# A change to a kernel

A Trainium2 kernel in raw Bass. Each change is traced through the code before it is run; then its result is given, and at the end why.

## The inputs

From the reference program:

~~~python
D_MODEL = 2048
BATCH = 1
SEQ = 256
DEPTH = 1
HEAD_DIM = 128
N_MIX_HEADS = D_MODEL // HEAD_DIM
NSA_HEADS = N_MIX_HEADS // 2
NSA_KV_GROUPS = 2
NSA_HPG = NSA_HEADS // NSA_KV_GROUPS
NSA_CMP_STRIDE = 16
NSA_CMP_LEN = 2 * NSA_CMP_STRIDE
NSA_SEL_BLOCK = 64
NSA_TOPN = 16
NSA_WINDOW = 512
NSA_FORCE_BONUS = 1.0e4
MOBA_HEADS = N_MIX_HEADS - NSA_HEADS
MOBA_BLOCK = 256
MOBA_TOPK = 3
Q_BLK = 64
MEM_LEN = 256
XA_HEADS = 4
XA_DIM = 128
PEER_HEADS = 8
PEER_NKEYS = 128
PEER_NEXPERTS = PEER_NKEYS * PEER_NKEYS
PEER_QDIM = 256
PEER_TOPK = 16
PEER_TOK_BLK = 128
DN_ALPHA = (2 * DEPTH) ** 0.25
DN_BETA = (8 * DEPTH) ** -0.25
LN_EPS = 1e-5
NSA_Q_COLS = NSA_HEADS * HEAD_DIM
NSA_KV_COLS = NSA_KV_GROUPS * HEAD_DIM
NSA_GATE_COLS = NSA_HEADS * 3
MOBA_COLS = MOBA_HEADS * HEAD_DIM
IN_SPLITS = [NSA_Q_COLS] + [NSA_KV_COLS] * 6 + [NSA_GATE_COLS] + [MOBA_COLS] * 3
IN_COLS = sum(IN_SPLITS)
kernel_name = 'nsa_moba_peer_deepnorm_hybrid'
def setup_inputs(seed: int = 0) -> dict:
    key = jax.random.key(seed)
    ks = jax.random.split(key, 24)
    nrm = lambda k, shape, s: jax.random.normal(k, shape, jnp.float32) * s
    L = DEPTH
    return {
        'x': nrm(ks[0], (BATCH, SEQ, D_MODEL), 1.0),
        'mem': nrm(ks[1], (BATCH, MEM_LEN, D_MODEL), 1.0),
        'w_in': nrm(ks[2], (L, D_MODEL, IN_COLS), D_MODEL ** -0.5),
        'cmp_pe_k': nrm(ks[3], (L, NSA_CMP_LEN, HEAD_DIM), 0.1),
        'cmp_w1_k': nrm(ks[4], (L, NSA_CMP_LEN, HEAD_DIM, HEAD_DIM), (NSA_CMP_LEN * HEAD_DIM) ** -0.5),
        'cmp_w2_k': nrm(ks[5], (L, HEAD_DIM, HEAD_DIM), HEAD_DIM ** -0.5),
        'cmp_pe_v': nrm(ks[6], (L, NSA_CMP_LEN, HEAD_DIM), 0.1),
        'cmp_w1_v': nrm(ks[7], (L, NSA_CMP_LEN, HEAD_DIM, HEAD_DIM), (NSA_CMP_LEN * HEAD_DIM) ** -0.5),
        'cmp_w2_v': nrm(ks[8], (L, HEAD_DIM, HEAD_DIM), HEAD_DIM ** -0.5),
        'w_out': nrm(ks[9], (L, NSA_Q_COLS + MOBA_COLS, D_MODEL), DN_BETA * (NSA_Q_COLS + MOBA_COLS) ** -0.5),
        'ln1_g': 1.0 + nrm(ks[10], (L, D_MODEL), 0.01),
        'ln1_b': nrm(ks[11], (L, D_MODEL), 0.01),
        'xa_wq': nrm(ks[12], (L, D_MODEL, XA_HEADS * XA_DIM), D_MODEL ** -0.5),
        'xa_wkv': nrm(ks[13], (L, D_MODEL, 2 * XA_HEADS * XA_DIM), D_MODEL ** -0.5),
        'xa_wo': nrm(ks[14], (L, XA_HEADS * XA_DIM, D_MODEL), DN_BETA * (XA_HEADS * XA_DIM) ** -0.5),
        'ln2_g': 1.0 + nrm(ks[15], (L, D_MODEL), 0.01),
        'ln2_b': nrm(ks[16], (L, D_MODEL), 0.01),
        'peer_wq': nrm(ks[17], (L, D_MODEL, PEER_HEADS * PEER_QDIM), D_MODEL ** -0.5),
        'peer_subkeys': nrm(ks[18], (L, PEER_HEADS, 2, PEER_NKEYS, PEER_QDIM // 2), (PEER_QDIM // 2) ** -0.5),
        'peer_u': nrm(ks[19], (L, PEER_NEXPERTS, D_MODEL), D_MODEL ** -0.5),
        'peer_v': nrm(ks[20], (L, PEER_NEXPERTS, D_MODEL), DN_BETA),
        'ln3_g': 1.0 + nrm(ks[21], (L, D_MODEL), 0.01),
        'ln3_b': nrm(ks[22], (L, D_MODEL), 0.01),
    }
def setup_inputs(seed=0):
    import zlib
    import numpy as np
    out = dict(_drawn_inputs(seed))
    spreads = {}
    factors = {'cmp_pe_k': 7.832, 'ln3_g': 5.529, 'ln3_b': 5.651}
    for name, (base, spread) in spreads.items():
        noise = np.random.default_rng([zlib.crc32(name.encode()), seed]).standard_normal(out[name].shape)
        drawn = base * np.exp(spread * noise) if base else spread * noise
        out[name] = __import__('jax').numpy.asarray(drawn.astype(out[name].dtype))
    for name, factor in factors.items():
        out[name] = (out[name] * factor).astype(out[name].dtype)
    return out
~~~

## The kernel

This version passes the check below. Parts that the changes do not touch are left out, as marked.

~~~python
from contextlib import ExitStack
import concourse.bass as bass
from concourse import mybir
F32 = mybir.dt.float32
F32R = mybir.dt.float32r
U32 = mybir.dt.uint32
ALU = mybir.AluOpType
ACT = mybir.ActivationFunctionType
AX_X = mybir.AxisListType.X
P = 128
T = 256
TT = T // P
D = 2048
KO = D // P
NQ = D // 512
# ... lines 16 to 19 left out
XA_H = 4
# ... lines 21 to 37 left out
S_PQ = 77
# ... lines 39 to 47 left out
R = 4
# ... lines 49 to 55 left out
ND = 192
# ... lines 57 to 60 left out
N_NQ, N_GATE, N_MQK, N_XK, N_XQ, N_PQ, N_U = 8, 16, 17, 33, 37, 41, 57
# ... lines 62 to 66 left out
A_XO = A_H1 + XA_H
# ... lines 68 to 93 left out
def build(nc, a):
    with ExitStack() as ctx:
# ... lines 96 to 99 left out
        bank = [ctx.enter_context(nc.psum_tensor(f"bank{i}", [P, 512], F32)) for i in range(8)]
        with ExitStack() as c0:
            ring_raw = sb("ring_raw", [P, R, 2048], c=c0)
            ring_hi = sb("ring_hi", [P, R, 2048], F32R, c0)
            ring_lo = sb("ring_lo", [P, R, 2048], F32R, c0)
            act_split = sb("act_split", [P, KO, 2, T], F32R, c0)
# ... lines 106 to 115 left out
        ident = sb("ident", [P, P])
# ... lines 117 to 131 left out
        hres = sb("hres", [P, TT, D])
# ... lines 133 to 160 left out
        with ExitStack() as c1:
            gb = sb("gb", [P, 2, D], c=c1)
            mem_raw = sb("mem_raw", [P, KO, T], c=c1)
            xk = sb("xk", [P, XA_H, T], c=c1)
            with ExitStack() as c2:
                pq_first = sb("pq_first", [P, 2, 2048], F32R, c2)
# ... lines 167 to 182 left out
        h2T = sb("h2T", [P, KO, ND])
# ... lines 184 to 212 left out
        actT_hi, actT_lo = act_split[:, :, 0, :], act_split[:, :, 1, :]
# ... lines 214 to 243 left out
        landed = [sem(f"landed{r}") for r in range(R)]
# ... lines 245 to 247 left out
        hi_ready = sem("hi_ready")
        lo_ready = sem("lo_ready")
        slots_done = sem("slots_done")
# ... lines 251 to 260 left out
        dve_nb = sem("dve_nb")
# ... lines 262 to 267 left out
        act_hi = sem("act_hi")
        act_lo = sem("act_lo")
# ... lines 270 to 300 left out
        ln_ready = sem("ln_ready")
        ht_done = sem("ht_done")
# ... lines 303 to 341 left out
        h2_ready = sem("h2_ready")
# ... lines 343 to 355 left out
        def _(sp):
            for q in range(4):
                k, c = slice(4 * q, 4 * q + 4), slice(512 * q, 512 * q + 512)
                sp.dma_start(act_raw[:, k, :], a["xT"][:, k, :]).then_inc(x_landed[q], 16)
                for r in range(2):
                    sp.dma_start(ring_raw[:, r, c], a["stream"][r][:, c]).then_inc(first_landed[r][q], 16)
            for s in range(2, R):
                sp.dma_start(ring_raw[:, s, :], a["stream"][s]).then_inc(landed[s], 16)
            for s in range(R, S_U0):
                sp.wait_ge(lo_ready, s - R + 1)
                sp.dma_start(ring_raw[:, s % R, :], a["stream"][s]).then_inc(landed[s % R], 16)
# ... lines 367 to 371 left out
            sp.wait_ge(lo_ready, S_U0)
            for x in range(RP):
                if x == R:
                    sp.wait_ge(slots_done, S_U0)
# ... lines 376 to 394 left out
            for n, t in enumerate((1, 0)):
                for j in range(NQ):
                    sp.wait_ge(ln_ready, 16 + NQ * n + j + 1)
                    cols = slice(j * 512, (j + 1) * 512)
                    sp.dma_start(a["out"].rearrange("(t p) d -> p t d", p=P)[:, t, cols], hres[:, t, cols]).then_inc(stored, 16)
            sp.wait_ge(stored, 16 * TT * NQ)
        @block.gpsimd
        def _(pool):
            st = Steps(pool, pool_step)
            st.done(pool.memset(ident[:], 0.0))
# ... lines 405 to 410 left out
            st.done(pool.affine_select(out=ident[:], in_=ident[:], compare_op=ALU.not_equal, fill=1.0, base=0,
# ... lines 412 to 422 left out
            pool.wait_ge(act_lo, A_X)
            pool.dma_start(pe_raw[:], a["peT"]).then_inc(const_landed, 16)
            pool.dma_start(w2[:], a["w2"]).then_inc(const_landed, 16)
            for u in range(UNITS):
                pool.wait_ge(r_ready, u + 1)
                for t, (c0, c1) in enumerate(((0, P), (P, 384))):
                    pool.tensor_scalar(z[:, u % DEEP, c0:c1], z[:, u % DEEP, c0:c1], rr[:, u % DEEP, t:t + 1], None,
                                       ALU.mult).then_inc(p_ready, 1)
            pool.wait_ge(act_lo, A_MIX)
            pool.dma_start(hres[:], a["x"]).then_inc(res_landed, 16)
            pool.dma_start(mem_raw[:], a["memT"]).then_inc(mem_landed, 16)
            for k in range(2):
                if k:
# ... lines 436 to 441 stand in the diff
            pool.iota(iota_row[:], [[1, P]], base=0, channel_multiplier=0, allow_small_or_imprecise_dtypes=True).then_inc(consts, 1)
            pool.wait_ge(slots_done, S_U0)
            for half in range(2):
                pool.dma_start(hrow[half * NS:(half + 1) * NS, :], hres[NS:P, 1, :]).then_inc(hrow_landed, 16)
            pool.wait_ge(eix_ready, 1)
            for half in range(2):
                pool.dma_start(eidx[half * NS:(half + 1) * NS, :],
                               eix[NS:P, half * GATHERS:(half + 1) * GATHERS]).then_inc(eidx_landed, 16)
            pool.wait_ge(eidx_landed, 32)
            for n in range(2 * GATHERS):
                if n >= BUFS:
# ... lines 453 to 466 left out
        def _(pe):
            PASSES = ((0, 0), (0, 1), (1, 0))
            ring = (ring_hi, ring_lo)
            act = (actT_hi, actT_lo)
            def block_slot(s, n, lap=None, fresh=None, tiles=(0, KO)):
                if tiles[0] == 0 and s > 1:
                    pe.wait_ge(lo_ready, s + 1 if lap is None else lap + (s + 1))
                for k in range(*tiles):
                    if fresh and k % 4 == 0:
                        pe.wait_ge(act_lo, fresh[k // 4])
                    if s < 2 and k % 4 == 0:
                        if k < 12:
                            pe.wait_ge(first_lo, k // 2 + s + 1)
                        else:
                            pe.wait_ge(lo_ready, s + 1)
                    hi, lo = (pq_first[:, w] if s == S_PQ else ring[w][:, s % R] for w in range(2))
                    pe.matmul(bank[n % 2][:, :], hi[:, k * P:(k + 1) * P], act_split[:, k].rearrange("p c t -> p (c t)"),
                              start=(k == 0), stop=False, skip_group_check=True)
                    last = pe.matmul(bank[n % 2][:, 0:T], lo[:, k * P:(k + 1) * P], actT_hi[:, k, :], start=False,
                                     stop=(k == KO - 1), skip_group_check=True)
                if tiles[1] == KO:
                    last.then_inc(slots_done, 1)
            def row_slot(s, q, nq, outs, fresh=None):
                r = s % R
                pe.wait_ge(lo_ready, s + 1)
                if fresh:
                    pe.wait_ge(act_lo, fresh)
                for t in range(TT):
                    for j in range(4):
                        k = 4 * q + j
                        for n, (x, w) in enumerate(PASSES):
                            last = pe.matmul(outs[t][:, :], act[x][:, k, t * P:(t + 1) * P],
                                             ring[w][:, r, j * 512:(j + 1) * 512],
                                             start=(q == 0 and j == 0 and n == 0),
                                             stop=(q == nq - 1 and j == 3 and n == 2))
                last.then_inc(slots_done, 1)
            def pair(m):
                return bank[2 + 2 * (m % 2)], bank[3 + 2 * (m % 2)]
            for q in range(4):
                for n in range(2):
                    block_slot(S_KC + n, n, fresh=(1, 2, 3, 4) if n == 0 else None, tiles=(4 * q, 4 * q + 4))
            for n in range(2, 8):
                pe.wait_ge(tb_out, n - 1)
                block_slot(S_KC + n, n)
# ... lines 511 to 525 left out
            for b in range(NSA_H):
                pe.wait_ge(tb_out, N_NQ + b - 1)
                block_slot(S_NQ + b, N_NQ + b)
# ... lines 529 to 535 left out
            block_slot(S_GATE, N_GATE)
# ... lines 537 to 541 left out
            for t in range(TT):
                last = pe.transpose(bank[7][:, t * P:(t + 1) * P], gateT[:, t * P:(t + 1) * P], ident[:])
# ... lines 544 to 574 left out
            def turn(u):
# ... lines 576 to 578 left out
                for i in range(3):
                    last = pe.transpose(bank[6 + u % 2][:, i * P:(i + 1) * P], z[:, u % DEEP, i * P:(i + 1) * P], ident[:])
                last.then_inc(pt_done, 1)
            def weigh(u):
# ... lines 583 to 589 left out
                if kind == 0:
                    pe.matmul(out[:, 0:T], vcm[:, h, :], pcT[:], start=True, stop=False, skip_group_check=True)
                pe.wait_ge(pt_out, u + 1)
                pe.matmul(out[:, 0:T], vN[:, 0, vcol:vcol + P], pT[:, u % 2, 0:T], start=(kind == 2), stop=False,
                          skip_group_check=True)
                pe.matmul(out[:, P:T], vN[:, 1, vcol:vcol + P], pT[:, u % 2, T:384], start=False, stop=True,
                          skip_group_check=True).then_inc(pv_done, 1)
            done = 0
            def moba_blocks(upto):
                nonlocal done
                while done < min(upto, 2 * MOBA_H):
                    pe.wait_ge(tb_out, N_MQK + done - 1)
                    block_slot(S_MQK + done, N_MQK + done)
# ... lines 603 to 623 left out
            for j in range(NQ):
                if j >= 2:
                    pe.wait_ge(dve_nb, 2 * (j - 1))
                for q in range(4):
                    row_slot(S_WOUT + 4 * j + q, q, 4, pair(3 + j), fresh=A_X + HEAD_QUARTERS.index(q) + 1 if j == 0 else None)
            for b in range(XA_H):
                pe.wait_ge(tb_out, N_XK + b - 1)
                block_slot(S_XK + b, N_XK + b, fresh=[A_MIX + 1 + q for q in range(4)] if b == 0 else None)
            pe.wait_ge(dve_nb, 6)
            def turn_residual(kq, banks, ready):
                pe.wait_ge(ln_ready, ready)
                for t in range(TT):
                    for i in range(4):
                        k = 4 * kq + i
                        last = pe.transpose(bank[banks[t]][:, i * P:(i + 1) * P], hres[:, t, k * P:(k + 1) * P], ident[:])
                    last.then_inc(ht_done, 1)
            for q in range(4):
                row_slot(S_XV + q, q, 4, pair(7))
                if q == 0:
                    pe.wait_ge(dve_nb, 8)
                if q >= 2:
                    pe.wait_ge(act_lo, A_MEM + 2 * (q - 1))
                turn_residual(q, HT_BANKS[q % 2], 2 * (q + 1))
            def turn_weights(h):
# ... lines 648 to 650 left out
                for kb in range(2):
                    for t in range(TT):
                        c = kb * T + t * P
                        last = pe.transpose(bank[6 + h % 2][:, c:c + P], xp[:, h, t * T + kb * P:t * T + kb * P + P], ident[:])
# ... lines 655 to 661 left out
            for b in range(XA_H):
                pe.wait_ge(tb_out, N_XQ + b - 1)
                block_slot(S_XQ + b, N_XQ + b, fresh=[A_MEM + 2 * (q + 1) for q in range(4)] if b == 0 else None)
# ... lines 665 to 670 left out
            for h in range(XA_H):
# ... lines 672 to 674 left out
                if h >= 2:
                    pe.wait_ge(act_lo, A_H1 + h - 1)
                for kb in range(2):
                    last = pe.matmul(bank[h % 2][:, 0:T], xv[:, kb, h * HD:(h + 1) * HD], xpT[:, h % 2, kb * T:(kb + 1) * T],
                                     start=(kb == 0), stop=(kb == 1))
                last.then_inc(xo_done, 1)
            pe.wait_ge(act_lo, A_XO)
            for t in range(TT):
                for j in range(NQ):
                    r = (S_XO + j) % R
                    if t == 0:
                        pe.wait_ge(lo_ready, S_XO + j + 1)
                    for i in range(4):
                        for n, (x, w) in enumerate(PASSES):
                            last = pe.matmul(bank[XO_BANKS[t][j]][:, :], act[x][:, i, t * P:(t + 1) * P],
# ... lines 690 to 705 stand in the diff
            for t in range(TT):
                for b in range(16):
                    last = pe.matmul(bank[4 * t + b // 4][:, (b % 4) * P:(b % 4 + 1) * P], pq[:, b, t * P:(t + 1) * P],
                                     subk[:, b, :], start=True, stop=True)
                last.then_inc(key_psum, 1)
            pe.wait_ge(key_out, 4)
            pe.wait_ge(h2_ready, 8)
            def early_slot(k, tiles=(0, KO)):
                if tiles[0] == 0:
                    pe.wait_ge(tb_out, N_U + k - 1)
                    pe.wait_ge(x_part[k % RP], 16 * (k // RP + 1))
                for ko in range(*tiles):
                    last = pe.matmul(bank[(N_U + k) % 2][:, 0:ND], experts[:, k % RP, ko * P:(ko + 1) * P], h2T[:, ko, :],
                                     start=(ko == 0), stop=(ko == KO - 1))
                if tiles[1] == KO:
# ... lines 721 to 723 left out
            for t in range(TT):
                pe.wait_ge(pick_ready, t + 1)
                for c in range(3):
                    last = pe.transpose(bank[2 + t][:, c * P:(c + 1) * P], pick[:, t, c].rearrange("p h k -> p (h k)"), ident[:])
# ... lines 728 to 741 left out
            def split_products(c, hi, lo, whole, j, first, final, fresh=False):
                rest = bank[C_BANK + j]
                pe.matmul(whole[:, :], w_split[:, c, 0:P], hi, start=first, stop=False, skip_group_check=True)
                pe.matmul(whole[:, :], w_split[:, c, ND:ND + P], hi, start=False, stop=False, skip_group_check=True)
                pe.matmul(rest[:, :], w_split[:, c, ND + P:ND + 2 * P], hi, start=fresh, stop=False, skip_group_check=True)
                pe.matmul(whole[:, :], w_split[:, c, 0:P], lo, start=False, stop=final, skip_group_check=True)
                return pe.matmul(rest[0:ND - P, :], w_split[:, c, P:ND], lo, start=False, stop=final, skip_group_check=True)
            def rest_products(c, hi, lo, j):
                rest = bank[C_BANK + j]
                pe.matmul(rest[:, :], w_split[:, c, ND + P:ND + 2 * P], hi, start=False, stop=False, skip_group_check=True)
                return pe.matmul(rest[0:ND - P, :], w_split[:, c, P:ND], lo, start=False, stop=(c == 7), skip_group_check=True)
            def whole_products(c, hi, lo, whole, first, final):
                pe.matmul(whole[:, :], w_split[:, c, 0:P], hi, start=first, stop=False, skip_group_check=True)
                pe.matmul(whole[:, :], w_split[:, c, ND:ND + P], hi, start=False, stop=False, skip_group_check=True)
                return pe.matmul(whole[:, :], w_split[:, c, 0:P], lo, start=False, stop=final, skip_group_check=True)
            pe.wait_ge(idx_out, 2)
            for c in range(N_EARLY):
                pe.wait_ge(w_ready, c + 1)
                pe.wait_ge(split_lo, c + 1)
                hi, lo = split(c)
                final = c == N_EARLY - 1
                for j in V0_LAST if final else V0_FIRST:
# ... lines 764 to 767 left out
                    cols = slice(j * 512, (j + 1) * 512)
                    last = split_products(c % 8, hi[:, cols], lo[:, cols], bank[V0_BANKS[j]], j, c == 0, final, c == 0)
# ... lines 770 to 772 left out
            def folded(j):
                pe.wait_ge(c_out, j + 1)
                if j >= 2:
                    pe.wait_ge(dve_nb, 16 + j - 1)
                cols = slice(j * 512, (j + 1) * 512)
# ... lines 778 to 784 left out
            for g in range(EARLY_G, GROUPS_P):
                for i in range(8):
# ... lines 787 to 793 left out
                    if i < U_SPLIT:
# ... lines 795 to 798 left out
                        hi, lo = split(m)
                        for ko in range(KO):
                            w = slice(ko * P, (ko + 1) * P)
                            pe.matmul(b[:, 0:2 * ND], hi[:, w], h2_split[:, ko].rearrange("p c t -> p (c t)"), start=(ko == 0),
                                      stop=False, skip_group_check=True)
                            last = pe.matmul(b[:, 0:ND], lo[:, w], h2_split[:, ko, 0, :], start=False, stop=(ko == KO - 1),
                                             skip_group_check=True)
                        last.then_inc(split_used, 1)
                    else:
                        tile, landing, count = raw_slot(2 * N_EARLY + PER_G * (g - EARLY_G) + i)
                        pe.wait_ge(landing, 16 * count)
                        for ko in range(KO):
                            last = pe.matmul(b[:, 0:ND], tile[:, ko * P:(ko + 1) * P], h2T[:, ko, :], start=(ko == 0),
                                             stop=(ko == KO - 1))
                        last.then_inc(u_done, 1)
                for j in range(NQ):
                    pe.wait_ge(v_out, 4 + max(0, NQ * (g - EARLY_G) + j - 1))
                    if g == GROUPS_P - 1 and j == NQ - 1:
                        break
                    for half in range(2):
                        m = split_v(g, 2 * j + half)
                        pe.wait_ge(split_lo, m + 1)
                        hi, lo = split(m)
# ... lines 822 to 847 left out
        def _(act):
            st = Steps(act, act_step)
            def high(s, lap=None):
                r, laps = s % R, 16 * (s // R + 1)
                act.wait_ge(landed[r], laps if lap is None else lap * (16 // R) + laps)
                if s == S_PQ:
                    act.copy(pq_first[:, 0], ring_raw[:, r, :]).then_inc(hi_ready, 1)
                    return
                if lap is not None:
                    act.wait_ge(slots_done, lap + (s - AHEAD))
                elif s >= R:
                    act.wait_ge(slots_done, s - AHEAD)
                act.copy(ring_hi[:, r, :], ring_raw[:, r, :]).then_inc(hi_ready, 1)
# ... lines 861 to 863 left out
            def rows_out(s, m, dst):
                act.wait_ge(slots_done, s + 1)
                for t in range(TT):
                    act.copy(dst(t), bank[2 + 2 * (m % 2) + t][:, :]).then_inc(act_nb, 1)
            def block_cross(s, n, scale=None):
                act.wait_ge(slots_done, s + 1)
# ... lines 870 to 876 left out
            for k in range(4):
                q = slice(4 * k, 4 * k + 4)
                act.wait_ge(x_landed[k], 16)
                act.copy(actT_hi[:, q, :], act_raw[:, q, :]).then_inc(act_hi, 1)
                c = slice(512 * k, 512 * k + 512)
                for r in range(2):
                    act.wait_ge(first_landed[r][k], 16)
                    act.copy(ring_hi[:, r, c], ring_raw[:, r, c]).then_inc(first_hi if k < 3 else hi_ready, 1)
            for s in range(2, AHEAD):
                high(s)
            for n in range(8):
                high(n + AHEAD)
                if n == 0:
                    act.wait_ge(act_lo, A_X)
# ... lines 891 to 894 left out
            def quarters_out(kv):
                act.wait_ge(quarter_psum, kv + 1)
                act.copy(quarters[:, kv, :], bank[6 + kv][:, 0:P]).then_inc(quarter_ready, 1)
# ... lines 898 to 904 left out
            act.copy(kcT[:], bank[6][:, 128:160]).then_inc(kc_ready, 1)
# ... lines 906 to 922 left out
            for b in range(2):
                act.wait_ge(vc_psum, b + 1)
                act.copy(vcm[:, 4 * b:4 * b + 4, :].rearrange("p h d -> p (h d)"), bank[4 + b][:, :]).then_inc(vc_ready, 1)
            act.wait_ge(pct_psum, 1)
            act.copy(pcT[:], bank[7][:, 0:T]).then_inc(pct_ready, 1)
# ... lines 928 to 933 left out
            def turned_out(u):
# ... lines 935 to 937 left out
                act.copy(pT[:, u % 2, :], bank[6 + u % 2][:, 0:384]).then_inc(pt_out, 1)
            def out_of_bank(u):
                h, i, kind = units[u][2], u // 3, u % 3
                if kind:
                    act.wait_ge(pv_done, u + 1)
                    act.copy(heads[:, h, :], bank[3 if kind == 2 else 2][:, 0:T]).then_inc(head_out, 1)
# ... lines 944 to 952 left out
            for u in range(UNITS + 2):
# ... lines 954 to 961 left out
                if u == UNITS - 2:
                    act.wait_ge(slots_done, S_WOUT)
                    for k in HEAD_QUARTERS[:2]:
                        q = slice(4 * k, 4 * k + 4)
                        act.wait_ge(head_out, 8)
                        act.copy(actT_hi[:, q, :], heads[:, q, :]).then_inc(act_hi, 1)
            for k in HEAD_QUARTERS[2:]:
                q = slice(4 * k, 4 * k + 4)
                act.wait_ge(head_out, 16)
                act.copy(actT_hi[:, q, :], heads[:, q, :]).then_inc(act_hi, 1)
            for s in range(S_WOUT, S_XK):
                high(s + AHEAD)
                if s >= S_XK - 4:
                    k = s - (S_XK - 4)
                    q = slice(4 * k, 4 * k + 4)
                    act.wait_ge(mem_landed, 16)
                    act.wait_ge(slots_done, s + 1)
                    act.copy(actT_hi[:, q, :], mem_raw[:, q, :]).then_inc(act_hi, 1)
# ... lines 980 to 985 left out
            def residual_high(kq, first):
                for t in range(TT):
                    act.wait_ge(ht_done, first + 2 * kq + t + 1)
                    act.copy(actT_hi[:, 4 * kq:4 * kq + 4, t * P:(t + 1) * P],
                             bank[HT_BANKS[kq % 2][t]][:].rearrange("p (k t) -> p k t", k=4)).then_inc(act_hi, 1)
            for q in range(4):
                high(S_XV + q + AHEAD)
                act.wait_ge(slots_done, S_XV + q + 1)
# ... lines 994 to 1005 left out
            def weights_out(h):
# ... lines 1007 to 1009 left out
                act.copy(xpT[:, h % 2, :], bank[6 + h % 2][:, :]).then_inc(xt_out, 1)
            cross_exp(2)
            weights_out(0)
            cross_exp(3)
            for h in range(1, XA_H + 1):
                if h < XA_H:
                    weights_out(h)
                if h:
                    act.wait_ge(xo_done, h)
                    act.copy(actT_hi[:, h - 1, :], bank[(h - 1) % 2][:, 0:T]).then_inc(act_hi, 1)
            high(S_XO + 3)
            high(S_PQ)
# ... lines 1022 to 1041 stand in the diff
                block_cross(S_PQ + b, N_PQ + b)
            act.wait_ge(key_psum, 1)
            for i in range(4):
                act.copy(sc[:, 4 * i:4 * i + 4, :].rearrange("p b k -> p (b k)"), bank[i][:, :]).then_inc(key_out, 1)
            def early_activation(k):
                act.wait_ge(u_done, k + 1)
                act.activation(early_chunk(k), bank[(N_U + k) % 2][:, 0:ND], ACT.Gelu_apprx_tanh).then_inc(tb_out, 1)
            for k in range(CHOICE_S):
                early_activation(k)
                if k == CHOICE_S - 4:
                    for t in (1, 0):
                        act.wait_ge(tv_ready, TT - t)
                        act.activation(pick[:, t, 2], tv[:, t], ACT.Exp).then_inc(te_done, 1)
                if k == CHOICE_S - 2:
                    for t in range(TT):
                        act.wait_ge(idx_psum, t + 1)
                        act.copy(idxT[:, :, t * P:(t + 1) * P],
                                 bank[2 + t][:, 0:384].rearrange("p (c t) -> p c t", c=3)).then_inc(idx_out, 1)
            for n in range(QUADS):
# ... lines 1061 to 1065 left out
                act.copy(stage[:, b, :, q4 * QUAD:(q4 + 1) * QUAD],
# ... lines 1067 to 1076 left out
            def split_high(m):
# ... lines 1078 to 1083 left out
                act.copy(split(m)[0], tile).then_inc(split_hi, 1)
            def w_high(c):
# ... lines 1086 to 1088 left out
                act.copy(w_split[:, c % 8, 2 * ND:2 * ND + NS], wt[:, c % 2, P:ND])
                act.copy(w_split[:, c % 8, 0:ND], wt[:, c % 2, :]).then_inc(w_hi, 1)
# ... lines 1091 to 1105 left out
            for m in range(N_EARLY):
                if m + 2 < N_EARLY:
                    w_high(m + 2)
                if m == H2_AT:
                    act.wait_ge(wt_ready, 4 * 8)
                    for n in range(2):
                        k = slice(8 * n, 8 * n + 8)
                        act.copy(h2_split[:, k, 0, :], h2T[:, k, :]).then_inc(h2_hi, 1)
                split_high(m + RH)
            for g in range(EARLY_G, GROUPS_P):
                for i in range(8):
# ... lines 1117 to 1119 left out
                    act.copy(ga[:, i % 2, :], bank[(N_U + i) % 2][:, ND:2 * ND]).then_inc(cross_out, 1)
# ... lines 1121 to 1126 left out
                for i in range(8):
# ... lines 1128 to 1132 left out
                    if g == GROUPS_P - 1 and i % 2:
# ... lines 1134 to 1137 left out
                        act.copy(accC[:, i // 2 * 512:(i // 2 + 1) * 512], bank[C_BANK + i // 2][:, :]).then_inc(c_out, 1)
            deviation(4, slice(1, 2))
            deviation(5, slice(0, 1))
        @block.vector
        def _(dve):
            st = Steps(dve, dve_step)
            def low(s, lap=None):
                r = s % R
                dve.wait_ge(hi_ready, s + 1 if lap is None else lap + (s + 1))
                if s == S_PQ:
                    part((pq_first[:, 0], pq_first[:, 1]), ring_raw[:, r, :]).then_inc(lo_ready, 1)
                    return
                dve.tensor_tensor(ring_lo[:, r, :], ring_raw[:, r, :], ring_hi[:, r, :].bitcast(F32),
                                  ALU.subtract).then_inc(lo_ready, 1)
# ... lines 1152 to 1155 left out
            def part(ap, src):
                return dve.tensor_tensor(ap[1], src, ap[0].bitcast(F32), ALU.subtract)
            for k in range(4):
                q = slice(4 * k, 4 * k + 4)
                dve.wait_ge(act_hi, k + 1)
                part((actT_hi[:, q, :], actT_lo[:, q, :]), act_raw[:, q, :]).then_inc(act_lo, 1)
                c = slice(512 * k, 512 * k + 512)
                for r in range(2):
                    if k < 3:
                        dve.wait_ge(first_hi, 2 * k + r + 1)
                    else:
                        dve.wait_ge(hi_ready, r + 1)
                    part((ring_hi[:, r, c], ring_lo[:, r, c]), ring_raw[:, r, c]).then_inc(first_lo if k < 3 else lo_ready, 1)
            for s in range(2, AHEAD):
                low(s)
            dve.wait_ge(act_lo, A_X)
            st.done(dve.memset(cmpT[:, :, T:], 0.0))
            dve.wait_ge(consts, 1)
            dve.tensor_reduce(join[:], ident[:].rearrange("p (j n) -> p n j", j=4), AX_X, ALU.add).then_inc(join_ready, 1)
# ... lines 1175 to 1225 left out
            dve.tensor_tensor(thn(zc), thn(zc), wide(mc), ALU.subtract).then_inc(zc_ready, 1)
# ... lines 1227 to 1284 left out
            def add_rows(s, bank0, j, scale, nb, stat):
                for t in range(TT):
                    h = hres[:, t, j * 512:(j + 1) * 512]
                    dve.scalar_tensor_tensor(out=h, in0=h, scalar=scale, in1=bank[bank0 + t][:, :], op0=ALU.mult,
                                             op1=ALU.add).then_inc(dve_nb, 1)
                if stat:
                    dve.wait_ge(dve_nb, nb)
                    for t in range(TT):
                        st.done(dve.bn_stats(stats[:, t, j, :], hres[:, t, j * 512:(j + 1) * 512]))
            def norm(gains, n, meanwhile=()):
# ... lines 1295 to 1306 left out
                for j in range(NQ + 1):
# ... lines 1308 to 1310 left out
                    if j < NQ:
                        c = slice(j * 512, (j + 1) * 512)
                        for t in range(TT):
                            st.done(dve.scalar_tensor_tensor(out=hres[:, t, c], in0=hres[:, t, c], scalar=mv2[:, t, 0:1],
                                                             in1=gains[:, 0, c], op0=ALU.subtract, op1=ALU.mult))
                    if j:
                        c = slice((j - 1) * 512, j * 512)
                        dve.wait_ge(dve_step, marked)
                        for t in range(TT):
                            dve.scalar_tensor_tensor(out=hres[:, t, c], in0=hres[:, t, c], scalar=rstd[:, t:t + 1],
                                                     in1=gains[:, 1, c], op0=ALU.mult, op1=ALU.add).then_inc(ln_ready, 1)
                    if spare and j in (0, 2):
                        spare.pop(0)()
            def add_folded(j):
                h = hres[:, 1, j * 512:(j + 1) * 512]
                dve.wait_ge(back_ready, j + 1)
                dve.scalar_tensor_tensor(out=h, in0=h, scalar=ALPHA, in1=bank[j % 2][:, :], op0=ALU.mult,
                                         op1=ALU.add).then_inc(dve_nb, 1)
                dve.wait_ge(dve_nb, 16 + j + 1)
                st.done(dve.bn_stats(stats[:, 1, j, :], h))
            def residual_low(kq, hi_first):
                for t in range(TT):
                    dve.wait_ge(act_hi, hi_first + 2 * kq + t + 1)
                    sl = (slice(None), slice(4 * kq, 4 * kq + 4), slice(t * P, (t + 1) * P))
                    part((actT_hi[sl], actT_lo[sl]),
                         bank[HT_BANKS[kq % 2][t]][:].rearrange("p (k t) -> p k t", k=4)).then_inc(act_lo, 1)
            for n, k in enumerate(HEAD_QUARTERS):
                q = slice(4 * k, 4 * k + 4)
                dve.wait_ge(act_hi, A_X + n + 1)
                part((actT_hi[:, q, :], actT_lo[:, q, :]), heads[:, q, :]).then_inc(act_lo, 1)
            for j in range(NQ):
                for q in range(4):
                    s = S_WOUT + 4 * j + q
                    low(s + AHEAD)
                    if j == NQ - 1:
                        k = slice(4 * q, 4 * q + 4)
                        dve.wait_ge(act_hi, A_MIX + q + 1)
                        part((actT_hi[:, k, :], actT_lo[:, k, :]), mem_raw[:, k, :]).then_inc(act_lo, 1)
                dve.wait_ge(slots_done, s + 1)
                dve.wait_ge(res_landed, 16)
                add_rows(s, 2 + 2 * ((3 + j) % 2), j, ALPHA, 2 * (j + 1), True)
            def second_block():
                block_sum(N_XK + 1, xk[:, 1, :])
                low(S_XK + 1 + AHEAD)
            norm(gb, 1, [lambda: low(S_XK + AHEAD), lambda: block_sum(N_XK, xk[:, 0, :]), second_block])
            for b in range(2, XA_H):
                low(S_XK + b + AHEAD)
                if b < XA_H - 1:
                    block_sum(N_XK + b, xk[:, b, :])
            for q in range(4):
                low(S_XV + q + AHEAD)
# ... lines 1362 to 1369 left out
            for b in range(XA_H):
                low(S_XQ + b + AHEAD)
# ... lines 1372 to 1387 left out
            for h in range(XA_H):
                dve.wait_ge(act_hi, A_H1 + h + 1)
                part((actT_hi[:, h, :], actT_lo[:, h, :]), bank[h % 2][:, 0:T]).then_inc(act_lo, 1)
            def add_half(t, j):
                dve.wait_ge(slots_done if t else xo_first, S_XO + j + 1 if t else j + 1)
                h = hres[:, t, j * 512:(j + 1) * 512]
                dve.scalar_tensor_tensor(out=h, in0=h, scalar=ALPHA, in1=bank[XO_BANKS[t][j]][:, :], op0=ALU.mult,
                                         op1=ALU.add).then_inc(dve_nb, 1)
                dve.wait_ge(dve_nb, 8 + 4 * t + j + 1)
# ... lines 1397 to 1402 left out
                st.settle()
                dve.reciprocal(rstd[:, t:t + 1], rstd[:, t:t + 1]).then_inc(var_ready, 1)
            def centred(t, j, gains):
                h = hres[:, t, j * 512:(j + 1) * 512]
                st.done(dve.scalar_tensor_tensor(out=h, in0=h, scalar=mv2[:, t, 0:1], in1=gains[:, 0, j * 512:(j + 1) * 512],
                                                 op0=ALU.subtract, op1=ALU.mult))
                return st.n
            def scaled(t, j, gains, mark, turn):
                h = hres[:, t, j * 512:(j + 1) * 512]
                dve.wait_ge(dve_step, mark)
                dve.wait_ge(rstd_ready, turn)
                dve.scalar_tensor_tensor(out=h, in0=h, scalar=rstd[:, t:t + 1], in1=gains[:, 1, j * 512:(j + 1) * 512],
# ... lines 1415 to 1424 stand in the diff
            for j in range(1, NQ):
                add_half(0, j)
            half_variance(0)
            add_half(1, 0)
            dve.wait_ge(gb_landed, 64)
            marks = [centred(0, j, gb) for j in range(2)]
            for j in range(NQ):
                scaled(0, j, gb, marks[j], 2)
                if j + 2 < NQ:
# ... lines 1434 to 1457 stand in the diff
                    low(S_PQ + b + R)
            def best16(n, values, top, index):
                for b in range(n):
                    st.done(dve.max(top(b, 0), values(b)))
                st.settle()
                for b in range(n):
                    st.done(dve.max_index(index(b, 0), top(b, 0), values(b)))
                for b in range(n):
                    st.done(dve.match_replace(values(b), top(b, 0), values(b), TAKEN))
                st.settle()
                for b in range(n):
                    st.done(dve.max(top(b, 1), values(b)))
                st.settle()
                for b in range(n):
                    st.done(dve.max_index(index(b, 1), top(b, 1), values(b)))
# ... lines 1473 to 1500 left out
            for t in (1, 0):
# ... lines 1502 to 1519 left out
                dve.tensor_tensor(tv[:, t], tv[:, t], spread(gsum[:, t]), ALU.subtract).then_inc(tv_ready, 1)
# ... lines 1521 to 1548 left out
            for c in (0, P):
                st.done(dve.tensor_tensor(fold[:, c:c + NS], ident[:, 0:NS], ident[:, NS:P], ALU.add))
# ... lines 1551 to 1564 left out
            def split_low(m):
                hi, lo = split(m)
                dve.wait_ge(split_hi, m + 1)
                dve.tensor_tensor(lo, raw_slot(split_slot(m))[0], hi.bitcast(F32), ALU.subtract).then_inc(split_lo, 1)
# ... lines 1569 to 1576 left out
            def w_low(c):
                dve.wait_ge(w_hi, c + 1)
                w, whole = w_split[:, c % 8, :], wt[:, c % 2, :]
                dve.tensor_tensor(w[:, ND:2 * ND], whole, w[:, 0:ND].bitcast(F32), ALU.subtract).then_inc(w_ready, 1)
            def gather_experts(g, j):
                cols = slice(j * 512, (j + 1) * 512)
                dve.wait_ge(split_used, split_v(g, 2 * j + 1) + 1)
                dve.wait_ge(v_out, 4 + max(0, NQ * (g - EARLY_G - 1) + j + 1))
                dve.tensor_tensor(hres[:, 0, cols], hres[:, 0, cols], bank[2 + j % 2][:, :], ALU.add).then_inc(v_out, 1)
            def last_norm(t, turn):
                dve.wait_ge(gb_landed, 96)
                marks = [centred(t, j, gb3) for j in range(2)]
                for j in range(NQ):
                    scaled(t, j, gb3, marks[j], turn)
                    if j + 2 < NQ:
                        marks.append(centred(t, j + 2, gb3))
# ... lines 1593 to 1601 left out
            for m in range(N_EARLY):
# ... lines 1603 to 1610 left out
                if m == H2_AT + 1:
                    for n in range(2):
                        k = slice(8 * n, 8 * n + 8)
                        dve.wait_ge(h2_hi, n + 1)
                        part((h2_split[:, k, 0, :], h2_split[:, k, 1, :]), h2T[:, k, :]).then_inc(h2_lo, 1)
                gathers(IN_G + IN_LOADING + IN_V0 * (m + 1) // N_EARLY)
            for n, j in enumerate(V0_LAST):
                if n < NQ - 1:
# ... lines 1619 to 1621 left out
                h = hres[:, 0, j * 512:(j + 1) * 512]
# ... lines 1623 to 1627 left out
            for g in range(EARLY_G, GROUPS_P):
# ... lines 1629 to 1646 left out
                for i in range(8):
                    if last_group and i == 7:
                        add_folded(NQ - 1)
                        half_variance(1)
                        last_norm(1, 4)
                    if i % 2:
                        j = i // 2
                        gather_experts(g, j)
                        if last_group:
                            dve.wait_ge(v_out, 4 + NQ * (LATE_G - 1) + j + 1)
                            st.done(dve.bn_stats(stats[:, 0, j, :], hres[:, 0, j * 512:(j + 1) * 512]))
                            if 0 < j < NQ - 1:
                                add_folded(j - 1)
                    if last_group and i == 6:
                        add_folded(NQ - 2)
                    if i + RH < 8 or not last_group:
                        split_low(split_v(g, i + RH))
                    gathers(before + IN_LATE_U + (IN_LATE - IN_LATE_U) * (i + 1) // 8)
            half_variance(0)
            last_norm(0, 5)
# ... lines 1667 to 1673 stand in the diff
C_BANK = 4
def causal_units():
    units = []
    for h in range(NSA_H):
        g = h // (NSA_H // GROUPS)
        units.append((B_NQ + h, B_KS + g, h, g * HD))
        units.append((B_NQ + h, B_KW + g, h, 256 + g * HD))
        units.append((B_MQ + 2 * h, B_MQ + 2 * h + 1, NSA_H + h, 512 + h * HD))
    return units
def lay_out(x):
    import numpy as np
    f = {k: np.asarray(v) for k, v in x.items()}
    def columns(w):
        n = w.shape[1] // P
        return w.reshape(KO, P, n, P).transpose(2, 1, 0, 3).reshape(n, P, KO * P)
# ... lines 1689 to 1697 left out
    stream[S_GATE].reshape(P, KO, P)[:, :, 0:24] = c["gl"].reshape(KO, P, 24).transpose(1, 0, 2)
# ... lines 1699 to 1707 left out
    stream[S_XO:S_PQ] = rows(f["xa_wo"][0])
    stream[S_PQ:S_U0] = columns(f["peer_wq"][0])
    u = f["peer_u"][0].reshape(GROUPS_P, 8, P, KO, P).transpose(0, 1, 4, 3, 2).reshape(GROUPS_P, 8, P, 2048)
    v = f["peer_v"][0].reshape(GROUPS_P, 2, 4, P, NQ, 512).transpose(0, 4, 1, 3, 2, 5).reshape(GROUPS_P, 8, P, 2048)
# ... lines 1712 to 1717 left out
    turned = lambda z: np.ascontiguousarray(z[0].T.reshape(KO, P, T).transpose(1, 0, 2))
    return {
        "stream": stream,
        "w1": w1,
        "xT": turned(f["x"]),
        "memT": turned(f["mem"]),
# ... lines 1724 to 1729 left out
        **{f"ln{i}_{n}": np.ascontiguousarray(f[f"ln{i}_{n}"][0]) for i in (1, 2, 3) for n in "gb"},
# ... lines 1731 to 1741 left out
~~~

## The check

Each version is built for the chip and then run in the instruction-level simulator with its race detector on. The run must end, and the outputs must be finite and agree with the reference within bounds. A version can fail by a data race, a semaphore race, a deadlock, NaN or inf, wrong values, a read of memory that it has not written, or a refusal by the build. The simulator fills memory that was never written with NaN and refuses most reads of bytes that still belong to an earlier tile. The race detector takes semaphore waits and drains, with what follows from them, as order. Queue order serves between TensorE's matmuls and transposes, except in the row-tile case below; on another engine it does not order a compute instruction's write after an earlier compute instruction's read, whatever the distance. It also counts as data races, when nothing orders them, two engines on one PSUM bank and 32-partition quadrant, reads included; two matmuls from different row tiles of one tiling mode into one bank and quadrant; and two Pool instructions in which different Q7 cores both read or both write the same 16 partitions, the cores being counted from each operand's start partition. A wait on an engine's compute instruction covers its earlier compute instructions. Most reads of SBUF or PSUM bytes last written under another tensor's name are refused, padding included.

## Change 1, to the kernel above

~~~diff
--- before.py
+++ after.py
@@ -436,6 +436,11 @@
                     pool.wait_ge(ln_ready, 8)
                 for j, name in enumerate((f"ln{k + 1}_g", f"ln{k + 1}_b")):
                     pool.dma_start(gb[:, j, :], a[name].partition_broadcast(P)).then_inc(gb_landed, 16)
+            pool.wait_ge(lo_ready, S_PQ + 1)
+            for s in range(S_PQ + 1, S_PQ + R):
+                pool.wait_ge(hi_ready, s + 1)
+                pool.tensor_tensor(ring_lo[:, s % R, :], ring_raw[:, s % R, :], ring_hi[:, s % R, :].bitcast(F32),
+                                   ALU.subtract).then_inc(lo_ready, 1)
             pool.wait_ge(ln_ready, 16)
             pool.wait_ge(slots_done, S_PQ + 1)
             pool.dma_start(subk[:], a["subkT"]).then_inc(subk_landed, 16)
@@ -690,16 +695,45 @@
                                              ring[w][:, r, i * 512:(i + 1) * 512], start=(i == 0 and n == 0),
                                              stop=(i == 3 and n == 2))
                     last.then_inc(slots_done if t else xo_first, 1)
-            for t in range(TT):
+            def turn_half(t, q):
+                pe.wait_ge(ln_ready, 8 + 4 * t + q + 1)
+                if t and q >= 2:
+                    pe.wait_ge(act_lo, A_XO + q - 1)
+                    pe.wait_ge(h2_ready, q - 1)
+                for i in range(4):
+                    k = 4 * q + i
+                    last = pe.transpose(bank[PQ_BANKS[t][q]][:, i * P:(i + 1) * P], hres[:, t, k * P:(k + 1) * P], ident[:])
+                last.then_inc(ht_done, 1)
+            def half_slot(b, t, q):
+                out = bank[(N_PQ + b) % 2]
+                if q == 0 and t == 0:
+                    pe.wait_ge(lo_ready, S_PQ + b + 1)
+                    pe.wait_ge(dve_nb, 8 + 4 + XO_BANKS[1].index((N_PQ + b) % 2) + 1)
+                if b == 0:
+                    pe.wait_ge(act_lo, A_XO + 4 * t + q + 1)
+                hi, lo = (pq_first[:, w] if b == 0 else ring[w][:, (S_PQ + b) % R] for w in range(2))
+                tokens = slice(t * P, (t + 1) * P)
+                for k in range(4 * q, 4 * q + 4):
+                    pe.matmul(out[:].rearrange("p (c t) -> p c t", c=2)[:, :, tokens], hi[:, k * P:(k + 1) * P],
+                              act_split[:, k, :, tokens], start=(t == 0 and k == 0), stop=False, skip_group_check=True)
+                    last = pe.matmul(out[:, tokens], lo[:, k * P:(k + 1) * P], actT_hi[:, k, tokens], start=False,
+                                     stop=(k == KO - 1), skip_group_check=True)
+                if t and q == 3:
+                    last.then_inc(slots_done, 1)
+            for q in range(4):
+                turn_half(0, q)
+            for q in range(4):
+                half_slot(0, 0, q)
+            for q in range(4):
+                half_slot(1, 0, q)
+            for q in range(4):
+                turn_half(1, q)
+            for b in range(2):
                 for q in range(4):
-                    pe.wait_ge(ln_ready, 8 + 4 * t + q + 1)
-                    for i in range(4):
-                        k = 4 * q + i
-                        last = pe.transpose(bank[XO_BANKS[t][q]][:, i * P:(i + 1) * P], hres[:, t, k * P:(k + 1) * P], ident[:])
-                    last.then_inc(ht_done, 1)
-            for b in range(16):
+                    half_slot(b, 1, q)
+            for b in range(2, 16):
                 pe.wait_ge(tb_out, N_PQ + b - 1)
-                block_slot(S_PQ + b, N_PQ + b, fresh=[A_XO + n for n in HALF_LOW] if b == 0 else None)
+                block_slot(S_PQ + b, N_PQ + b)
             pe.wait_ge(tb_out, N_U)
             pe.wait_ge(dve_nb, 16)
             pe.wait_ge(subk_landed, 16)
@@ -1022,20 +1056,23 @@
             deviation(2, slice(0, 1))
             for b in range(1, 4):
                 high(S_PQ + b)
+            def turned(t, q):
+                return bank[PQ_BANKS[t][q]][:].rearrange("p (k t) -> p k t", k=4)
             def turned_high(t, q):
+                act.wait_ge(ht_done, 8 + 4 * t + q + 1)
+                act.copy(actT_hi[:, 4 * q:4 * q + 4, t * P:(t + 1) * P], turned(t, q)).then_inc(act_hi, 1)
+            def turned_whole(t, q):
                 n = (P, ND - P)[t]
-                act.wait_ge(ht_done, 8 + 4 * t + q + 1)
-                turned = bank[XO_BANKS[t][q]][:].rearrange("p (k t) -> p k t", k=4)
-                act.copy(actT_hi[:, 4 * q:4 * q + 4, t * P:(t + 1) * P], turned).then_inc(act_hi, 1)
-                act.copy(h2T[:, 4 * q:4 * q + 4, t * P:t * P + n], turned[:, :, 0:n]).then_inc(h2_ready, 1)
+                act.copy(h2T[:, 4 * q:4 * q + 4, t * P:t * P + n], turned(t, q)[:, :, 0:n]).then_inc(h2_ready, 1)
             act.wait_ge(slots_done, S_PQ)
-            turned_high(0, 0)
-            turned_high(0, 1)
+            for q in range(4):
+                turned_high(0, q)
             deviation(3, slice(1, 2))
-            turned_high(0, 2)
-            turned_high(0, 3)
+            for q in range(4):
+                turned_whole(0, q)
             for q in range(4):
                 turned_high(1, q)
+                turned_whole(1, q)
             for b in range(16):
                 if b and b + AHEAD < 16:
                     high(S_PQ + b + AHEAD)
@@ -1415,10 +1452,9 @@
                                          op0=ALU.mult, op1=ALU.add).then_inc(ln_ready, 1)
             def half_low(t, q):
                 dve.wait_ge(act_hi, A_XO + 4 * t + q + 1)
-                dve.wait_ge(h2_ready, 4 * t + q + 1)
                 sl = (slice(None), slice(4 * q, 4 * q + 4), slice(t * P, (t + 1) * P))
                 part((actT_hi[sl], actT_lo[sl]),
-                     bank[XO_BANKS[t][q]][:].rearrange("p (k t) -> p k t", k=4)).then_inc(act_lo, 1)
+                     bank[PQ_BANKS[t][q]][:].rearrange("p (k t) -> p k t", k=4)).then_inc(act_lo, 1)
             low(S_XO + 3)
             add_half(0, 0)
             low(S_PQ)
@@ -1434,24 +1470,20 @@
                     marks.append(centred(0, j + 2, gb))
             for j in range(1, NQ):
                 add_half(1, j)
+            half_low(0, 0)
             half_variance(1)
-            half_low(0, 0)
             half_low(0, 1)
-            marks = [centred(1, j, gb) for j in range(2)]
-            scaled(1, 0, gb, marks[0], 3)
+            marks = [centred(1, 0, gb)]
             half_low(0, 2)
-            scaled(1, 1, gb, marks[1], 3)
-            marks.append(centred(1, 2, gb))
-            half_low(1, 0)
-            scaled(1, 2, gb, marks[2], 3)
-            marks.append(centred(1, 3, gb))
-            half_low(1, 1)
-            scaled(1, 3, gb, marks[3], 3)
+            marks.append(centred(1, 1, gb))
             half_low(0, 3)
-            half_low(1, 2)
-            half_low(1, 3)
-            for b in range(1, R):
-                low(S_PQ + b)
+            for j in range(NQ):
+                scaled(1, j, gb, marks[j], 3)
+                if j + 2 < NQ:
+                    marks.append(centred(1, j + 2, gb))
+            for q in range(4):
+                half_low(1, q)
+            dve.wait_ge(lo_ready, S_PQ + R)
             for b in range(16):
                 block_sum(N_PQ + b, pq[:, b, :])
                 if b + R < 16:
@@ -1667,7 +1699,7 @@
 HT_BANKS = ((6, 7), (2, 3))
 HEAD_QUARTERS = (0, 2, 1, 3)
 XO_BANKS = ((2, 3, 4, 5), (1, 0, 6, 7))
-HALF_LOW = (4, 5, 7, 8)
+PQ_BANKS = ((2, 3, 4, 5), (6, 7, 2, 3))
 V0_BANKS = (2, 3, 0, 1)
 V0_FIRST = (0, 1, 2, 3)
 V0_LAST = (3, 2, 0, 1)
~~~

### Trace

1. Hunks in order.
 - Pool: three new `pool.tensor_tensor` for slots S_PQ+1..S_PQ+3; they touch ring_raw, ring_hi, ring_lo, hi_ready and lo_ready.
 - PE: `turn_half` and `half_slot` replace the transpose loop and blocks 0 and 1; banks 0, 1 and PQ_BANKS; semaphores ln_ready, act_lo, h2_ready, ht_done, dve_nb, lo_ready, slots_done.
 - Act: `turned_high` is split into `turned_high` (act_hi) and `turned_whole` (h2_ready), in a new order.
 - DVE: `half_low` loses `dve.wait_ge(h2_ready, 4 * t + q + 1)` and reads PQ_BANKS.
 - DVE: the sequence is reordered; `low(S_PQ + b)` for b=1..3 is replaced by `dve.wait_ge(lo_ready, S_PQ + R)`.
 - Constants: HALF_LOW is removed and PQ_BANKS = ((2,3,4,5),(6,7,2,3)) is added.

2. Is lo_ready, now incremented by two engines, a semaphore race? DVE `low(S_PQ)` brings it to 78. Pool waits for 78, then raises it to 79, 80 and 81. DVE's next increment comes after its wait for S_PQ+R = 81. Each value has one producer, so SP's wait for 79 before reloading raw slot 82%4 = 2 means Pool's first subtraction. This closes.

3. Is ring_lo free when Pool writes it? Slot 78%4 = 2 was last read by PE for slot 74. `high` waits `slots_done, s - AHEAD` before raising hi_ready; AHEAD is not printed, but R-1 = 3 makes it 75, exactly slot 74 finished. Pool waits hi_ready 79 behind that. For 79 and 80 the values are 76 and 77. The DVE's earlier ring_lo writes precede lo_ready 78. Operands are all SBUF, on 128 partitions from partition 0; the bitcast matches the replaced DVE form, and the Trainium skill bars GpSimd from PSUM. This closes.

4. Are banks 0 and 1 free for `half_slot`? N_PQ = 41, so b=0 uses bank 1 and b=1 uses bank 0. XO_BANKS[1].index(1) = 0 gives dve_nb 13, which is add_half(1,0). index(0) = 1 gives 14, which is add_half(1,1). Both match `8 + 4 * t + j + 1`. Block 2 waits tb_out 42, before writing bank 1 again. This closes.

5. Do the two token halves accumulate properly in one bank? At t=0, k=0 `start` clears the whole bank's bits, then writes columns 0:128 and 256:384. At t=1 the columns 128:256 and 384:512 still have clear bits, so the first matmul overwrites and later ones add. The page on PSUM in the Trainium skill states this per-column behaviour on trn2. The transposes between go to banks 6, 7, 2 and 3, not 0 or 1. Shapes [P,2,128] agree on both sides. The order closes too: act_lo A_XO+1..+4 come from half_low(0,0..3), and +5..+8 from half_low(1,0..3).

6. Are PE's transposes into PQ_BANKS ordered against earlier readers? turn_half(0,q) waits ln_ready 9+q, behind add_half(0,q). turn_half(1,0) and (1,1) use banks 6 and 7, last read by add_half(1,2) and (1,3), which precede scaled(1,0) on DVE. turn_half(1,2) rewrites bank 2 after act_lo A_XO+1 and h2_ready 1, covering both readers. turn_half(1,3) waits A_XO+2 and h2_ready 2. This closes.

7. Is there a cycle? PE waits act_lo A_XO+4 before turning t=1. DVE issues half_low(0,3) before any scaled(1,j), and needs only act_hi A_XO+4, from turned_high(0,3), which precedes deviation(3) on Act. scaled(1,0) needs rstd_ready 3, and half_variance(1) comes before it on DVE. Pool needs ln_ready 8 and hi_ready up to 81, all produced earlier. No cycle shows. The marks list holds two entries before the loop, and four by the end.

8. Now the removed wait. Who reads bank PQ_BANKS[t][q] after the transposes? Three instructions:
 - Act `turned_high(t, q)`, reading `turned(t, q)`, which raises act_hi.
 - Act `turned_whole(t, q)`, reading the same bank, which raises h2_ready.
 - DVE `half_low(t, q)`, `part(... bank[PQ_BANKS[t][q]] ...)`, waiting only on `act_hi, A_XO + 4 * t + q + 1`.
 The old half_low waited for h2_ready as well, so DVE read after both Act copies. What now orders turned_whole against half_low?

9. First trip, t=0, q=0, bank 2. DVE runs half_low(0,0), then half_variance(1), whose reciprocal raises var_ready. Act runs deviation(3) before turned_whole(0,0). The body of deviation is left out; if it waits for that var_ready, the pair is ordered. That one pair may be safe.

10. Next trip, t=0, q=1, bank 3. half_low(0,1) comes after half_variance(1) on DVE, so var_ready does not cover it. turned_whole has no wait at all. act_hi A_XO+2 comes from turned_high(0,1), before turned_whole. Nothing orders the DVE read of bank 3 against the Act copy. q=2 and q=3 (banks 4 and 5) are alike: DVE waits for no h2_ready before them.

11. Last trips, t=1. Act issues turned_high(1,q), then turned_whole(1,q) at once. For q=0 act_hi reaches A_XO+5 and releases half_low(1,0) on bank 6, just as turned_whole(1,0) reads bank 6. DVE's earlier waits there are rstd_ready 3 and act_hi, neither raised after turned_whole(1,0). For q=1 the act_hi increment of turned_high(1,1) follows turned_whole(1,0), but not turned_whole(1,1). For q=3 turned_whole(1,3) is also unordered.

12. Does read against read count? Both copies cover all 128 partitions of one bank, hence the same quadrants. The check counts two engines on one bank and quadrant, reads included. The Trainium skill's PSUM page likewise says that ScalarE reading with VectorE reading raises a collision. So the suspicion of step 8 stands.

13. Weighing: lo_ready sharing, ring reuse, bank reuse, accumulation bits and the wait chains close. The unordered Act and DVE reads of banks 3, 4, 5 (t=0) and 6, 7, 2, 3 (t=1) are present whatever the timing. The first is half_low(0,1) against turned_whole(0,1) on bank 3. The forecast is a data race reported as a PSUM bank conflict.

Verdict before the run: it fails with a data race (chance of passing: 4 in 100).

### Result

The version failed with a data race.

~~~text
PsumBankConflict: PSUM bank conflict (core 0): Activation READ(bank3) and the earlier DVE READ(bank3) both use PSUM bank 3, partitions 0-31, and nothing orders them: the earlier instruction is DVE instruction #375 and engine Activation is only synchronized with DVE instructions through #374.
Prior Instruction I-15251 : DVE TensorTensor wait:S[act_hi]>=26 out=[dt.float32r@act_split_set+2304:[[8192, 128], [512, 4], [1, 128]]] in=[dt.float32@bank3_set:[[512, 128], [1, 512]], dt.float32@act_split_set+2048:[[8192, 128], [512, 4], [1, 128]]] op=AluOpType.subtract  update:S[act_lo]++1
Current Instruction I-12537 : ACT TensorCopy out=[dt.float32@h2T_set+768:[[3072, 128], [192, 4], [1, 128]]] in=[dt.float32@bank3_set:[[512, 128], [1, 512]]]  update:S[h2_ready]++1
~~~

## Trying a fix

Step 10 found it. `act_hi` >= 26 is half_low(0,1) on bank 3; offset 768 = 4 * 192 in `h2T` is turned_whole(0,1). `turned_whole` needs an `act_lo` wait for each q and t. Restoring the `h2_ready` wait likely deadlocks half_low(0,0) through deviation(3).

~~~diff
--- before.py
+++ after.py
@@ -1064,4 +1064,5 @@
             def turned_whole(t, q):
                 n = (P, ND - P)[t]
+                act.wait_ge(act_lo, A_XO + 4 * t + q + 1)
                 act.copy(h2T[:, 4 * q:4 * q + 4, t * P:t * P + n], turned(t, q)[:, :, 0:n]).then_inc(h2_ready, 1)
             act.wait_ge(slots_done, S_PQ)
~~~

Each `turned_whole(t, q)` now follows the `half_low` of its bank, in the order DVE raises `act_lo`. The new risk is a cycle: half_low(0, q) needs only turned_high(0, q), which Act issues before deviation(3); half_low(1, q) needs turned_high(1, q) and scaled rows, whose rstd_ready 3 likely comes from deviation(3). All precede the wait, so no cycle shows. A fault hidden in left-out lines remains possible. Chance of passing: 87 in 100.

The patched version passed the check.

The patched version passed, so Act's whole copy behind `half_low` orders these bank reads in the simulator; no chip ran it. The wait cures the fault and keeps the change. It gives up overlap: `turned_high(1, q + 1)` now also stands behind `half_low(1, q)`. The pair at t=0, q=0 may already have been ordered (step 9). The deadlock of the rejected alternative is a guess through the left-out `deviation` and was not run.

## Why change 1 failed

The deciding rule is the check's: two engines on one PSUM bank and quadrant need an order, reads included. Before the change `half_low` waited for `h2_ready, 4 * t + q + 1`, so DVE read each bank after both Act copies. The `act_hi` wait that remains covers only `turned_high`.

A run on a chip can go wrong too: the Trainium skill's PSUM page records overlapping ScalarE and VectorE reads of one bank and quadrant as raising `PSUM_COLLISION`, mostly with wrong data. No chip run shows it here.

The trace in hindsight. Step 10 decided it, with the reported pair; step 12 supplied the read-against-read rule. Step 9 leaned on the left-out body of `deviation`; the synchronization through #374 fits its guess, likely by way of var_ready. Step 3's AHEAD of R-1 fits the printed calls: `high(S_PQ + b + AHEAD)` from b = 1 must go on after `high(S_PQ + 3)`. The further pairs of steps 10 and 11 (banks 4 and 5, then 6, 7, 2 and 3) were not reported, as the message names one pair; the patched version orders them by the same act_lo wait. Its pass also bears out the closings on lo_ready sharing, ring reuse, split accumulation and the wait chains, in the simulator.

To carry over. When a wait is removed or a copy is moved past the increment that stood for it, list every engine's access to the PSUM bank and find an order for each cross-engine pair on one 32-partition quadrant, reads against reads included.
